# A change to a kernel

A Trainium2 kernel in raw Bass. Each change is traced through the code before it is run; then its result is given, and at the end why.

## The inputs

From the reference program:

~~~python
D_MODEL = 1024
BATCH = 1
SEQ = 512
DEPTH = 2
ROPE_THETA = 10000.0
QBLOCK = 128
NORM_EPS = 1e-6
NEG_INF = -1e30
MLA_HEADS = 8
MLA_Q_LORA = 384
MLA_KV_LORA = 256
MLA_NOPE = 64
MLA_ROPE = 32
MLA_V = 64
SWA_HEADS = 8
SWA_KV_HEADS = 2
SWA_HD = 64
SWA_WINDOW = 128
DIFF_HEADS = 4
DIFF_HD = 64
FOX_HEADS = 8
FOX_HD = 64
FORGET_BIAS_MEAN = 3.0
EVEN_WIDTH = MLA_HEADS * MLA_V + SWA_HEADS * SWA_HD
ODD_WIDTH = DIFF_HEADS * 2 * DIFF_HD + FOX_HEADS * FOX_HD
EVEN_SPLITS = [MLA_Q_LORA, MLA_KV_LORA, MLA_ROPE, SWA_HEADS * SWA_HD,
               SWA_KV_HEADS * SWA_HD, SWA_KV_HEADS * SWA_HD, EVEN_WIDTH]
ODD_SPLITS = [DIFF_HEADS * 2 * DIFF_HD, DIFF_HEADS * 2 * DIFF_HD, DIFF_HEADS * 2 * DIFF_HD,
              FOX_HEADS * FOX_HD, FOX_HEADS * FOX_HD, FOX_HEADS * FOX_HD, FOX_HEADS, ODD_WIDTH]
EVEN_IN = sum(EVEN_SPLITS)
ODD_IN = sum(ODD_SPLITS)
N_MIXERS = 2
CONV_WIDTH = 31
HGRN_HEADS = 8
HGRN_DK = D_MODEL // HGRN_HEADS
CHUNK = 64
D_FF = 4 * D_MODEL
def setup_inputs(seed=0):
    out = dict(first_inputs(seed))
    for name, value in second_inputs(seed + 1).items():
        if name != "x":
            out[name + "_2"] = value
    return out
def setup_inputs(seed=0):
    import zlib
    import numpy as np
    out = dict(_drawn_inputs(seed))
    spreads = {}
    factors = {'b_ada': 2.865,
     'g_pre': 4.902,
     'g_post': 6.233,
     'ev_q_norm': 8.0,
     'ev_kv_norm': 8.0,
     'ev_sinks': 8.0,
     'od_subln': 34.402,
     'norm1_g_2': 4.009,
     'ada_b_2': 2.728,
     'conv_dw_b_2': 21.962,
     'conv_ln_g_2': 5.139,
     'conv_ln_b_2': 43.147,
     'hgrn_lb_logits_2': 8.0,
     'hgrn_gn_g_2': 6.204,
     'norm2_g_2': 4.842}
    for name, (base, spread) in spreads.items():
        noise = np.random.default_rng([zlib.crc32(name.encode()), seed]).standard_normal(out[name].shape)
        drawn = base * np.exp(spread * noise) if base else spread * noise
        out[name] = __import__('jax').numpy.asarray(drawn.astype(out[name].dtype))
    for name, factor in factors.items():
        out[name] = (out[name] * factor).astype(out[name].dtype)
    return out
~~~

## The kernel

This version passes the check below. Parts that the changes do not touch are left out, as marked.

~~~python
import itertools
import numpy as np
import concourse.bass as bass
from concourse import mybir
from contextlib import ExitStack
F32, F32R, BF16, U8 = mybir.dt.float32, mybir.dt.float32r, mybir.dt.bfloat16, mybir.dt.uint8
ALU, ACT, AX = mybir.AluOpType, mybir.ActivationFunctionType, mybir.AxisListType
P, S, D = 128, 512, 1024
C = D // P
NT = S // P
RING = 4
RAW_RING = 3
AHEAD = RING - 1
ADA_RING = 2
ADA_FIRST = 16
# ... lines 16 to 18 left out
TAPS = 31
PAD = TAPS // 2
FF_GROUP = 8
def columns(parts):
    at, where = 0, {}
    for name, n in parts:
        where[name] = (at, n)
        at += n
    return where, at
VECTORS, NV = columns([
# ... lines 29 to 35 stand in the diff
def shape_tables():
    t = np.zeros((P, NTAB), np.float32)
    def put(name, a):
        at, n = TABLES[name]
        t[:a.shape[0], at:at + n] = a
    put("ident", np.eye(P, dtype=np.float32))
    put("ones", np.ones((P, P), np.float32))
    p64 = np.zeros((P, P), np.float32)
# ... lines 44 to 74 left out
def chunked(v):
    v = np.asarray(v).reshape(-1, P)
    return v.T
def pack_vectors(I):
    v = np.zeros((P, NV), np.float32)
    def put(name, a):
        at, n = VECTORS[name]
        v[:a.shape[0], at:at + n] = a
    for l in (0, 1):
        put(f"b_ada{l}", chunked(I["b_ada"][l])); put(f"ada_b{l}", chunked(I["ada_b_2"][l]))
    put("g_pre", chunked(I["g_pre"])); put("g_post", chunked(I["g_post"]))
    put("q_norm", chunked(I["ev_q_norm"])); put("kv_norm", chunked(I["ev_kv_norm"]))
    put("sinks", np.broadcast_to(I["ev_sinks"].reshape(1, 8), (P, 8)))
    put("forget", I["od_forget_bias"].reshape(8, 1))
    put("lam", np.broadcast_to(I["od_lambda"].reshape(1, 256), (P, 256)))
    put("subln", chunked(I["od_subln"]))
    put("norm1", chunked(I["norm1_g_2"])); put("norm2", chunked(I["norm2_g_2"]))
    put("dw_w", I["conv_dw_w_2"][0].reshape(TAPS, 8, P).transpose(2, 1, 0).reshape(P, 8 * TAPS))
# ... lines 93 to 98 stand in the diff
    return w[:, col:col + m].reshape(k, P, m).transpose(1, 0, 2).reshape(P, k * m)
def weight_tiles(I):
    ev, od, hg, ci = I["ev_w_in"][0], I["od_w_in"][0], I["hgrn_w_in_2"][0], I["conv_w_in_2"][0]
    out = []
    out += [tile_of(ev, c) for c in (0, 128, 256, 384, 512, 576)]
    out += [tile_of(ev, 672 + 128 * j) for j in (4, 5, 0, 1, 2, 3)]
    out += [tile_of(ev, 1440 + 128 * j) for j in (4, 5, 6, 7, 0, 1, 2, 3)]
    out += [tile_of(I["ev_w_uq"][0], 96 * h, 96) for h in range(8)]
# ... lines 107 to 115 left out
    for l in (0, 1):
# ... lines 117 to 120 left out
        else:
            for h in range(8):
                out += [tile_of(hg, 1024 * part + 128 * h) for part in range(5)]
            out += [tile_of(I["hgrn_w_out_2"][0], 128 * j) for j in range(8)]
        for g in range(4):
            out += [tile_of(I["mlp_w1_2"][l], 1024 * g + 128 * j) for j in range(8)]
            out += [tile_of(I["mlp_w2_2"][l][1024 * g:1024 * (g + 1)], 128 * j) for j in range(8)]
    full = np.zeros((len(out), P, D), np.float32)
    for n, t in enumerate(out):
        full[n, :, :t.shape[1]] = t
    return full
# ... lines 132 to 137 stand in the diff
    return np.ascontiguousarray(np.broadcast_to(np.stack([I["c"][0], I["c_2"][0]])[None], (P, 2, D)))
N_TILES = 20 + 16 + 16 + 33 + 8 + 24 + 64 + 48 + 64
N_ADA = 144
PARTITION_END = 229344
class Signal:
    def __init__(self, sem):
        self.sem, self.total = sem, 0
    def take(self, n):
        m = Mark(self.sem, self.total)
        self.total += n
        return m
class Mark:
    def __init__(self, sem, base):
        self.sem, self.base = sem, base
    def at(self, k, less=0):
        return k + (self.base - less)
def build(nc, x_in, vec_in, tab_in, mask_in, w_in, ada_in, cond_in, out):
    ctx = ExitStack()
    with ctx:
        sems = {}
        free_places = {"a_split": 2, "glu": 2}
        def signal(name):
            if name not in sems:
                sems[name] = Signal(ctx.enter_context(nc.semaphore(name)))
                sems[name].total = free_places.get(name, 0)
            return sems[name]
        def sb(name, shape, dt=F32):
            return ctx.enter_context(nc.sbuf_tensor(name, shape, dt))
        XT = sb("xT", [P, C, S])
        hh_at = (nc.sbuf_base + 31) // 32 * 32
        hl_at = hh_at + 4 * C * S
        HH, HL = sb("h_hi", [P, C, S], F32R), sb("h_lo", [P, C, S], F32R)
        assert nc.sbuf_base == hl_at + 4 * C * S
        RAW = sb("w_raw", [P, RAW_RING, D])
        WH, WL = sb("w_hi", [P, RING, D], F32R), sb("w_lo", [P, RING, D], F32R)
# ... lines 173 to 175 left out
        MOD, MODRAW = sb("mod", [P, N_ADA]), sb("mod_sums", [P, N_ADA])
        COND = sb("cond", [P, D])
        GAIN = sb("gains", [P, 64])
# ... lines 179 to 184 left out
        def view(kb, shape, size=None):
            n = int(np.prod(shape))
            a = AR[:, int(kb * 256):int(kb * 256) + n]
            if len(shape) == 1:
                return a
            names = "abcd"[:len(shape)]
            return a.rearrange(f"p ({' '.join(names)}) -> p {' '.join(names)}", **{names[i]: shape[i] for i in range(len(shape))})
        def place_at(name, offset, shape, dt=F32):
            return nc.alloc_sbuf_tensor_at(name, shape, dt, offset=offset)
        bank = [ctx.enter_context(nc.psum_tensor(f"bank{i}", [P, S], F32)) for i in range(8)]
        def vec(name, i=0, n=1):
            at, _ = VECTORS[name]
            return VEC[:, at + i:at + i + n]
# ... lines 198 to 204 left out
        first_ada = [ctx.enter_context(nc.semaphore(f"first_ada{i}")) for i in range(ADA_FIRST // 2)]
        cond_in_sbuf = ctx.enter_context(nc.semaphore("cond_in_sbuf"))
        x_here = Mark(ctx.enter_context(nc.semaphore("x_here")), 0)
        ones_here = Mark(ctx.enter_context(nc.semaphore("ones_here")), 0)
        vectors_in = ctx.enter_context(nc.semaphore("vectors_in"))
# ... lines 210 to 214 left out
        ada_summed = ctx.enter_context(nc.semaphore("ada_summed"))
        out_sent = ctx.enter_context(nc.semaphore("out_sent"))
        class Own:
            def __init__(self, name):
                self.sem, self.n = ctx.enter_context(nc.semaphore(name)), 0
# ... lines 220 to 234 left out
        def after(mark, k):
            return Mark(mark.sem, mark.base + k)
        next_tile = [0]
        tile_width = []
        bank_read = {}
# ... lines 240 to 243 left out
        def ada_next(tiles):
            places = {}
            for t in tiles:
                if ada_given[0] < N_ADA:
                    places[t] = (ada_given[0],)
                    ada_given[0] += 1
            return places
        class Stage:
            steps = 1
            def pe(self, e): pass
            def act(self, e): pass
            def dve(self, e): pass
            def pool(self, e): pass
            def pe_step(self, e, i): self.pe(e)
            def act_step(self, e, i): self.act(e)
# ... lines 259 to 266 stand in the diff
                self.lo = lo if callable(lo) else lambda k: lo[:, k, :]
                next_tile[0] += count
                tile_width.extend([K * M] * count)
                if isinstance(chunks, Mark):
                    chunks = [after(chunks, k) for k in range(K)]
                self.dve_work, self.chunks = dve_work, chunks
                self.ready, self.evac, self.who = ready, evac, evac_engine
                self.free = signal("evacuated_" + evac_engine).take(count)
                self.banks, self.before = [banks[t % len(banks)] for t in range(count)], []
                for t, b in enumerate(self.banks):
                    self.before.append(bank_read.get(b))
                    bank_read[b] = (self.free.sem, self.free.at(t + 1))
            def matmuls(self, t, ks):
                slot, o = (self.n0 + t) % RING, bank[self.banks[t]][0:self.M, :]
                for k in ks:
                    cols = slice(k * self.M, (k + 1) * self.M)
                    nc.tensor.matmul(o, WH[:, slot, cols], self.hi(k), start=(k == 0), stop=False)
                    nc.tensor.matmul(o, WH[:, slot, cols], self.lo(k), start=False, stop=False)
                    last = nc.tensor.matmul(o, WL[:, slot, cols], self.hi(k), start=False, stop=(k == self.K - 1))
                return last
            def place_of(self, i):
                t, p = i // self.parts, i % self.parts
# ... lines 289 to 294 stand in the diff
                            free_bank(pe, self.before[t])
                        if t == 0 and self.chunks[k]:
                            pe.wait_ge(self.chunks[k].sem, self.chunks[k].at(1))
                        last = self.matmuls(t, (k,))
                        if k == self.K - 1:
                            last.then_inc(tile_done, 1)
            def pe_step(self, pe, i):
                t, p = self.place_of(i)
# ... lines 303 to 313 left out
                for k in range(p * self.K // self.parts, (p + 1) * self.K // self.parts):
                    if self.chunks and t == 0 and self.chunks[k]:
                        pe.wait_ge(self.chunks[k].sem, self.chunks[k].at(1))
                    last = self.matmuls(t, (k,))
                if p == self.parts - 1:
                    last.then_inc(tile_done, 1)
# ... lines 320 to 334 left out
            def dve_step(self, dve, i):
                t, p = self.place_of(i)
                for t in range(self.outer) if i == 0 else (t,):
                    self.dve_tile(dve, t, p)
# ... lines 339 to 351 left out
        class Interleaved(Project):
            def pe_part(self, pe, t, part):
                n = self.n0 + t
                if part == 0:
                    pe.wait_ge(*lower_half(n))
                    free_bank(pe, self.before[t])
                last = self.matmuls(t, range(part * self.K // 4, (part + 1) * self.K // 4))
                if part == 3:
                    last.then_inc(tile_done, 1)
            def act_part(self, act, t):
                n = self.n0 + t
                self.evacuate(act, t)
                split_hi(act, n + AHEAD)
            def dve_part(self, dve, t):
                split_lo(dve, self.n0 + t + AHEAD)
        def plain_evac(dst, at, func=ACT.Copy, rows=slice(0, P)):
            place = dst if callable(dst) else lambda k: dst[:, k, :]
            def evac(eng, b, t, j, half, free):
# ... lines 370 to 399 stand in the diff
        class ModBias(Stage):
            def __init__(self, first, end):
                self.first, self.end, self.read = first, end, signal("mod_ready").take(1)
            def dve(self, dve):
                dve.wait_ge(ada_summed, self.end)
                n = self.end - self.first
                nc.vector.tensor_tensor(MOD[:, self.first:self.end], MODRAW[:, self.first:self.end], vec("b_ada0", self.first, n), ALU.add).then_inc(self.read.sem, 1)
                dve.wait_ge(self.read.sem, self.read.at(1))
        def norm_scratch(kb):
            return view(kb, (2, S)), view(kb + 4, (2, S)), view(kb + 8, (2, S)), view(kb + 12, (S,)), view(kb + 14, (S,))
        class Norm(Stage):
            def __init__(self, src, n, gain, bias, hi, lo, at, scratch_kb=16, ready=(), out=None, add=None, func=None, layer=False, sums=4, scratch=None):
# ... lines 412 to 422 left out
                bank_read[sums] = (self.std.sem, self.std.at(1))
                self.before_mean = bank_read.get(6)
                if layer:
                    bank_read[6] = (self.mean_ready.sem, self.mean_ready.at(1))
            def pe_step(self, pe, k):
                if k == 0:
                    for m, c in self.ready:
                        pe.wait_ge(m.sem, m.at(c))
                    free_bank(pe, self.before)
                    if self.layer:
                        free_bank(pe, self.before_mean)
                        for c in range(self.n):
                            nc.tensor.matmul(bank[6][:], ones, self.src(c), start=(c == 0), stop=(c == self.n - 1)).then_inc(self.sq_used.sem, 1)
                if k < self.n:
                    pe.wait_ge(self.sq_ready.sem, self.sq_ready.at(k + 1))
                    nc.tensor.matmul(self.bank[:], ones, self.sq[:, k % 2, :], start=(k == 0), stop=(k == self.n - 1)).then_inc(self.sq_used.sem, 1)
            def act_step(self, act, i):
# ... lines 440 to 458 left out
                    nc.scalar.activation(self.rstd[:], self.bank[:], ACT.Sqrt, bias=vec("eps"), scale=1.0 / (P * self.n)).then_inc(self.std.sem, 1)
                elif self.out is None and i <= 2 * self.n:
# ... lines 461 to 464 left out
                    t, hi = self.t[:, k % 2, :], self.hi[:, self.at + k, :]
# ... lines 466 to 472 left out
            def dve_step(self, dve, i):
# ... lines 474 to 488 left out
                if self.out is not None:
# ... lines 490 to 493 left out
                    if self.addto is None:
                        nc.vector.scalar_tensor_tensor(dst, self.src(k), self.gain(k), self.rstd[:], ALU.mult, ALU.mult).then_inc(self.t_ready.sem, 1)
                    else:
# ... lines 497 to 500 left out
                        nc.vector.tensor_tensor(dst, self.addto(k), self.t[:, k % 2, :], ALU.add).then_inc(self.t_ready.sem, 1)
                    return
                if k < self.n:
                    if k >= 2:
                        dve.wait_ge(self.split.sem, self.split.at(k - 1))
                    gain = 1.0 if self.func else self.gain(k)
                    nc.vector.scalar_tensor_tensor(self.t[:, k % 2, :], self.src(k), gain, self.rstd[:], ALU.mult, ALU.mult).then_inc(self.t_ready.sem, 1)
                if k >= 1:
                    j = k - 1
                    dve.wait_ge(self.h_ready.sem, self.h_ready.at(j + 1))
                    hi, lo = self.hi[:, self.at + j, :], self.lo[:, self.at + j, :]
                    if self.func or not self.bias:
                        h = self.h if self.func else self.t
                        nc.vector.tensor_tensor(lo, h[:, j % 2, :], hi.bitcast(F32), ALU.subtract).then_inc(self.split.sem, 1)
                    else:
                        nc.vector.scalar_tensor_tensor(lo, self.t[:, j % 2, :], self.bias(j), hi.bitcast(F32), ALU.add, ALU.subtract).then_inc(self.split.sem, 1)
        stat_column = itertools.cycle((96, 104, 112, 120))
        class TokenNorm(Stage):
            def __init__(self, src, n, gain, made, added=0, hi=None, lo=None, bias=None, out=None, add=None, func=None, centered=False, scratch_kb=16, banks=(4, 5), mod=None):
                self.src = src if callable(src) else lambda k: src[:, k, :]
                self.n, self.gain, self.added, self.hi, self.lo, self.bias = n, gain, added, hi, lo, bias
# ... lines 522 to 528 stand in the diff
                self.summed, self.rooted = signal("squares_summed").take(self.groups), signal("rooted").take(6 if centered else 2)
                self.spread, self.normed = signal("root_spread").take(1), signal("normed").take(n)
                self.h_ready, self.split = signal("gained").take(0 if out else n), signal("h_split").take(0 if out else n)
                self.banks = banks[:2 if centered else 1]
                self.before = [bank_read.get(b) for b in self.banks]
                for b in self.banks:
                    bank_read[b] = (self.normed.sem, self.normed.at(n))
                at = next(stat_column)
                self.root, self.mean = STAT[:, at:at + NT], STAT[:, at + NT:at + 2 * NT]
            def sum_block(self, to, rows, first):
                for j in range(NT):
                    last = nc.tensor.matmul(bank[self.banks[0]][:, to + j:to + j + 1], rows[:, j * P:(j + 1) * P], ones[:, 0:1],
                                            start=(first and j == 0), stop=True, skip_group_check=True)
                return last
            def pe_step(self, pe, i):
# ... lines 544 to 547 left out
                if m and i == n - 1:
                    pe.wait_ge(self.added_up.sem, self.added_up.at(m - 1))
                    self.sum_block(0, self.total, True).then_inc(self.summed.sem, 1)
# ... lines 551 to 559 left out
                elif i == n:
                    pe.wait_ge(self.rooted.sem, self.rooted.at(6 if self.centered else 2))
                    for b, columns in zip(self.banks, (self.root, self.mean)):
                        for j in range(NT):
                            last = nc.tensor.matmul(bank[b][:, j * P:(j + 1) * P], columns[:, j:j + 1].to_broadcast([P, P]), ident, start=True, stop=True)
                    last.then_inc(self.spread.sem, 1)
            def act_step(self, act, i):
# ... lines 567 to 579 left out
                        nc.scalar.activation(self.root, self.root, ACT.Sqrt, bias=vec("eps"), scale=1.0).then_inc(self.rooted.sem, 1)
                    else:
                        act.wait_ge(self.summed.sem, self.summed.at(self.groups))
                        nc.scalar.activation(self.root, bank[self.banks[0]][:, 0:NT], ACT.Sqrt, bias=vec("eps"), scale=1.0 / (P * n)).then_inc(self.rooted.sem, 1)
                    if self.func:
                        nc.scalar.activation(STAT[:, 95:96], vec("zero"), self.func)
                elif self.out is None and i <= 2 * n:
# ... lines 587 to 590 left out
                    t, hi = self.t[:, k % 2, :], self.hi[:, k, :]
# ... lines 592 to 598 left out
            def dve_step(self, dve, i):
# ... lines 600 to 630 left out
            def add_scaled(self, dve, k):
# ... lines 632 to 644 left out
                nc.vector.tensor_tensor(self.out(k), self.addto(k), self.t[:, k % 2, :], ALU.add).then_inc(self.normed.sem, 1)
            def scale(self, dve, k):
                if k == 0:
                    dve.wait_ge(self.spread.sem, self.spread.at(1))
                if k < self.n:
                    if k >= 2:
                        dve.wait_ge(self.split.sem, self.split.at(k - 1))
                    t, root = self.t[:, k % 2, :], bank[self.banks[0]][:]
                    if self.centered:
                        dve_done(nc.vector.tensor_tensor(t, self.src(k), root, ALU.mult))
                        dve.wait_ge(dve_done.sem, dve_done.n)
                        nc.vector.tensor_tensor(t, t, bank[self.banks[1]][:], ALU.add).then_inc(self.normed.sem, 1)
                    else:
                        nc.vector.scalar_tensor_tensor(t, self.src(k), self.gain(k), root, ALU.mult, ALU.mult).then_inc(self.normed.sem, 1)
                if k >= 1:
                    j = k - 1
                    dve.wait_ge(self.h_ready.sem, self.h_ready.at(j + 1))
                    hi, lo = self.hi[:, j, :], self.lo[:, j, :]
                    if self.func:
                        nc.vector.tensor_tensor(lo, self.h[:, j % 2, :], hi.bitcast(F32), ALU.subtract).then_inc(self.split.sem, 1)
                    else:
                        nc.vector.scalar_tensor_tensor(lo, self.t[:, j % 2, :], self.bias(j), hi.bitcast(F32), ALU.add, ALU.subtract).then_inc(self.split.sem, 1)
# ... lines 667 to 671 left out
        class Do(Stage):
            def __init__(self, pe=None, act=None, dve=None, pool=None):
                self._pe, self._act, self._dve, self._pool = pe, act, dve, pool
            def pool(self, e):
                if self._pool: self._pool(e)
            def pe(self, e):
                if self._pe: self._pe(e)
            def act(self, e):
# ... lines 680 to 690 stand in the diff
        def first_lo(pool):
            for n in range(AHEAD):
                split_lo(pool, n)
        def setup_dve(dve):
            dve.wait_ge(inputs_in, 32)
            for i, name in enumerate(("ident", "causal", "before")):
                nc.vector.tensor_copy(BM[:, i, :], tab(name)).then_inc(consts_ready.sem, 1)
            nc.vector.tensor_copy(MASKS[:].rearrange("p a b c -> p (a b c)"), view(64, (2 * len(LEVELS) * P,))).then_inc(consts_ready.sem, 1)
# ... lines 699 to 702 left out
        def second_cond_act(act):
            act.wait_ge(cond_in_sbuf, 32)
            nc.scalar.activation(COND[:], COND[:], ACT.Silu).then_inc(cond_ready.sem, 1)
        class Tokens(Stage):
            def __init__(self, items, ready=(), banks=(6, 7)):
                self.items, self.ready, self.banks, self.steps = items, ready, banks, len(items)
                self.done, self.copied = signal("v_transposed").take(len(items)), signal("v_copied").take(len(items))
                self.before = []
                for i in range(len(items)):
                    b = banks[i % len(banks)]
                    self.before.append(bank_read.get(b))
                    bank_read[b] = (self.copied.sem, self.copied.at(i + 1))
            def pe_step(self, pe, i):
# ... lines 716 to 725 left out
                for t in range(NT):
                    last = nc.tensor.transpose(b[:, t * w:(t + 1) * w], src[:, t * P:(t + 1) * P], tab("ident", slice(p0, p0 + w), p0, w))
                last.then_inc(self.done.sem, 1)
# ... lines 729 to 733 left out
        class Rope(Stage):
            def __init__(self, items, perm, cos, sin, t1, t2, ready=(), banks=(4, 5)):
                self.items, self.perm, self.cos, self.sin, self.t1, self.t2, self.ready = items, perm, cos, sin, t1, t2, ready
                self.banks, self.steps = banks, len(items)
                self.rotated, self.roped = signal("rotated").take(len(items)), signal("roped").take(len(items))
                self.before = []
                for i in range(len(items)):
                    b = banks[i % len(banks)]
                    self.before.append(bank_read.get(b))
                    bank_read[b] = (self.roped.sem, self.roped.at(i + 1))
            def pe_step(self, pe, i):
                if i == 0:
                    for m, k in self.ready:
                        pe.wait_ge(m.sem, m.at(k))
                z, rows, made = self.items[i]
                if made:
                    pe.wait_ge(made.sem, made.at(1))
                free_bank(pe, self.before[i])
                n = rows.stop - rows.start
                b = bank[self.banks[i % len(self.banks)]]
                nc.tensor.matmul(b[rows, :], tab(self.perm, rows, rows.start, n), z, start=True, stop=True).then_inc(self.rotated.sem, 1)
            def dve_step(self, dve, i):
# ... lines 756 to 769 left out
        class Copies(Stage):
            def __init__(self, items, on="pool"):
                self.items, self.on, self.steps = items, on, len(items)
                self.copied = signal("keys_copied_" + on).take(len(items))
# ... lines 774 to 779 left out
            def dve_step(self, dve, i):
                if self.on == "dve":
                    dst, src, made = self.items[i]
                    for m in made:
                        dve.wait_ge(m.sem, m.at(1))
                    if i:
                        dve.wait_ge(self.copied.sem, self.copied.at(i))
                    nc.vector.tensor_copy(dst, src).then_inc(self.copied.sem, 1)
        class Attention(Stage):
            TURN, SUM = 2, 3
            def __init__(self, heads, scale, finish, e, pt, ready=(), window=False, sink=None, forget=None, lam=None, dv=64, made=None):
# ... lines 791 to 809 left out
            def pe_step(self, pe, u):
                U = len(self.units)
# ... lines 812 to 858 left out
            def act_step(self, act, u):
                U = len(self.units)
# ... lines 861 to 882 left out
            def dve_step(self, dve, u):
                U = len(self.units)
# ... lines 885 to 940 left out
        class Keep:
            split = None
            def __init__(self, place):
                self.place = place
            def take(self, dve, g, read):
                nc.vector.tensor_copy(self.place(g), bank[7][:]).then_inc(read.sem, 1)
        class Gated:
            def __init__(self, n, gates, tmp, hi, lo, gated):
                self.gates, self.tmp, self.hi, self.lo, self.gated = gates, tmp, hi, lo, gated
                self.done = signal("out_split").take(n)
            def take(self, dve, g, read):
                dve.wait_ge(self.gated.sem, self.gated.at(g + 1))
                if g:
                    dve.wait_ge(self.done.sem, self.done.at(g))
                nc.vector.scalar_tensor_tensor(self.tmp[:], bank[7][:], 0.5, self.gates(g), ALU.mult, ALU.mult).then_inc(read.sem, 1)
                dve.wait_ge(read.sem, read.at(g + 1))
            def split(self, dve, g):
                dve_done(nc.vector.tensor_copy(self.hi(g), self.tmp[:]))
                dve.wait_ge(dve_done.sem, dve_done.n)
                nc.vector.tensor_tensor(self.lo(g), self.tmp[:], self.hi(g).bitcast(F32), ALU.subtract).then_inc(self.done.sem, 1)
        def weave(*tracks):
            order = []
            for n, (stage, start, every, *span) in enumerate(tracks):
                first, end = span or (0, stage.steps)
                order += [(start + every * (i - first), n, i, stage) for i in range(first, end)]
            for _, _, i, stage in sorted(order, key=lambda o: o[:3]):
                schedule.append((stage, i))
        def gate_gain(l):
            ready = signal("gains").take(1)
            def dve(d):
                nc.vector.tensor_tensor(GAIN[:, 8:16], MOD[:, 24 * l + 16:24 * l + 24], vec("g_post", 8 * l, 8), ALU.mult).then_inc(ready.sem, 1)
                d.wait_ge(ready.sem, ready.at(1))
            return Do(None, None, dve)
        def mod_gain(l):
            at = 24 * l
            ready = signal("gains").take(1)
            def dve(d):
                nc.vector.scalar_tensor_tensor(GAIN[:, 0:8], MOD[:, at + 8:at + 16], 1.0, vec("g_pre", 8 * l, 8), ALU.add, ALU.mult).then_inc(ready.sem, 1)
# ... lines 979 to 982 left out
        class GateProject(Project):
            def __init__(self, count, K, M, hi, lo, place, **more):
                self.place, self.turned_on = place, signal("gate_tanh").take(count)
                Project.__init__(self, count, K, M, hi, lo, [], self.times, evac_engine="dve", **more)
            def times(self, dve, b, t, j, half, free):
                dve.wait_ge(self.turned_on.sem, self.turned_on.at(t + 1))
                nc.vector.scalar_tensor_tensor(self.place(t), self.place(t), 1.0, b[:], ALU.add, ALU.mult).then_inc(free.sem, 1)
            def act_step(self, act, i):
                Project.act_step(self, act, i)
                t, p = i // self.parts, i % self.parts
                if t and (p == 1 or t == self.count):
# ... lines 994 to 1006 stand in the diff
                      ready=[(after(a1.free, 3), 2)], sums=7)
            tv = Tokens([(Z[:, SV, :], 0, P, VS, after(a1.free, SV))], banks=(6,))
            whole = slice(0, P)
            r2 = Rope([(Z[:, z, :], whole, after(a1.free, z)) for z in (SK, SQ, SQ + 1, SQ + 2, SQ + 3)], "perm64", "cos64", "sin64", view(44, (S,)), view(46, (S,)))
            keys = Copies([(Z[0:64, SV, :], Z[0:64, SK, :], (r2.roped, tv.copied)), (Z[64:128, SV, :], Z[0:64, SK, :], ()),
                           (Z[0:64, SK, :], Z[64:128, SK, :], ())], on="dve")
            weave((a1, 2, 1), (Do(constants_pe, None, setup_dve), 3.1, 1), (nq, 3.2, 1, 0, 4), (nk, 6.4, 1, 0, 3), (r2, 7.3, 1, 0, 1), (tv, 8.4, 1), (keys, 8.5, 0.1), (r2, 9.3, 1, 1, 5))
# ... lines 1014 to 1023 left out
            E, PT = [view(48 + 2 * r, (S,)) for r in range(4)], [view(56, (S,)), view(80, (S,))]
# ... lines 1025 to 1032 left out
            Y = lambda k: places[k][0][:, places[k][1], :]
# ... lines 1034 to 1038 left out
            def add(eng, b, t, j, half, free):
                nc.vector.tensor_tensor(Y(t), b[:], Y(t), ALU.add).then_inc(free.sem, 1)
# ... lines 1041 to 1047 left out
        def odd_norm(made):
            gains = mod_gain(1)
            return TokenNorm(XT, C, lambda k: GAIN[:, k:k + 1], made, hi=HH, lo=HL, bias=lambda k: MOD[:, 24 + k:25 + k], banks=(5,)), gains
        class HeadNorm(Stage):
            def __init__(self, items, gates, hi, lo, scale, sq, tmp, sums, ready, gated, free):
                self.items, self.gates, self.hi, self.lo, self.scale, self.sq, self.tmp = items, gates, hi, lo, scale, sq, tmp
                n = len(items)
                self.n, self.steps, self.ready, self.gated, self.free = n, 3 * n + 1, ready, gated, free
                self.squared, self.summed, self.rooted = signal("head_squared").take(n), signal("head_summed").take(n), signal("head_rooted").take(2)
                self.spread, self.scaled, self.split = signal("head_spread").take(n), signal("head_scaled").take(n), signal("head_split").take(n)
                self.bank, self.before = bank[sums], bank_read.get(sums)
                bank_read[sums] = (self.scaled.sem, self.scaled.at(n))
                self.root = STAT[:, 48:48 + NT * n]
            def pe_step(self, pe, i):
# ... lines 1062 to 1064 left out
                if i < n:
                    pe.wait_ge(self.squared.sem, self.squared.at(i + 1))
                    for j in range(NT):
                        last = nc.tensor.matmul(self.bank[:, NT * i + j:NT * i + j + 1], self.sq[i % 2][:, j * P:(j + 1) * P], ones[:, 0:1], start=True, stop=True)
                    last.then_inc(self.summed.sem, 1)
                elif n < i <= 2 * n:
# ... lines 1071 to 1074 left out
                    for j in range(NT):
                        last = nc.tensor.matmul(self.bank[:, j * P:(j + 1) * P], self.root[:, NT * k + j:NT * k + j + 1].to_broadcast([P, P]), ident, start=True, stop=True)
# ... lines 1077 to 1087 left out
                    nc.scalar.activation(self.root, self.bank[:, 0:NT * n], ACT.Sqrt, bias=vec("eps"), scale=1.0 / P).then_inc(self.rooted.sem, 1)
            def dve_step(self, dve, i):
# ... lines 1090 to 1093 left out
                elif n < i <= 2 * n:
                    k = i - n - 1
                    src, gain = self.items[k]
# ... lines 1097 to 1111 left out
        class Split(Stage):
            def __init__(self, src, n, hi, lo, ready):
                self.src, self.n, self.hi, self.lo, self.ready = src, n, hi, lo, ready
                self.high, self.split = signal("o_hi").take(n), signal("o_split").take(n)
# ... lines 1116 to 1125 left out
        def odd_layer(n1):
            G, Z = view(0, (8, S)), view(16, (25, S))
# ... lines 1128 to 1165 left out
            E, PT = [view(2 * r, (S,)) for r in range(6)], [view(12, (S,)), view(14, (S,))]
# ... lines 1167 to 1183 left out
            Y = view(50, (8, S))
# ... lines 1185 to 1246 left out
            def __init__(self, U, Y, diagonals, glu, on_pe, banks=(4, 5)):
                self.U, self.Y, self.diagonals, self.glu, self.on_pe, self.banks = U, Y, diagonals, glu, on_pe, banks
                self.steps = 2 * C
                self.ends = list(itertools.accumulate(TAPS - n + 1 for n in on_pe))
                self.taps, self.diagonal, self.summed = signal("taps").take(self.ends[-1]), signal("tap_diagonals").take(C), signal("taps_summed").take(C)
                self.before = [bank_read.get(b) for b in banks]
                for c in (C - 2, C - 1):
                    bank_read[banks[c % 2]] = (self.taps.sem, self.taps.at(self.ends[c]))
                self.made = [Mark(self.taps.sem, self.taps.base + self.ends[c] - 1) for c in range(C)]
# ... lines 1256 to 1294 left out
        def conv_layer(n1):
            W = S + 2 * PAD
            U, Y, SG = view(0, (8, W)), view(18, (8, S)), view(36, (2, S))
# ... lines 1298 to 1322 left out
        class Gates(Stage):
            def __init__(self, h, buf, projected, woven):
                self.h, self.buf, self.projected, self.woven = h, buf, projected, woven
                self.gated, self.mixed, self.logged = signal("gate_sigmoid").take(2), signal("gate_mixed").take(2), signal("gate_logged").take(2)
                self.kmul = signal("k_scaled").take(2)
            def act(self, act):
                B, K, Q, GF = (self.buf[k] for k in "B K Q GF".split())
# ... lines 1330 to 1349 left out
                    nc.vector.tensor_scalar(self.buf["K"][:, d, :], self.buf["K"][:, d, :], om, None, ALU.mult).then_inc(self.kmul.sem, 1)
# ... lines 1351 to 1355 left out
            def __init__(self, head, SQ, R, T):
                self.head, self.SQ, self.R, self.T = head, SQ, R, T
                self.squared, self.summed, self.rooted, self.applied = (signal(k).take(1) for k in ("o_squared", "o_square_summed", "o_square_read", "o_applied"))
                self.scaled = signal("o_rstd").take(1)
# ... lines 1360 to 1366 left out
                nc.scalar.activation(self.R, bank[4][:], ACT.Ln, bias=vec("eps"), scale=1.0 / P).then_inc(self.rooted.sem, 1)
# ... lines 1368 to 1374 left out
        class HgrnHead(Stage):
            def __init__(self, h, buf, gates, tokens, last_norm, weave=None):
                self.h, self.gates, self.tokens, self.last_norm, self.weave = h, gates, tokens, last_norm, weave
                self.Q, self.K, self.B, self.VT, self.A, self.AX = buf["Q"], buf["K"], buf["B"], buf["VT"], buf["A"], buf["AX"]
                self.DX, self.X, self.QS, self.KE, self.E2, self.OS, self.ET = (buf[k] for k in ("DX", "X", "QS", "KE", "E2", "OS", "ET"))
                self.dx, self.ex = signal("decay_ready").take(16), signal("decay_exp").take(18)
                self.x_ready, self.scored, self.picked = signal("level_ready").take(16), signal("level_scored").take(20), signal("level_picked").take(16)
                self.ax, self.pv = signal("cross_ready").take(4), signal("pv_done").take(2)
                self.summed = signal("o_copied").take(1)
                self.o_ready = signal("o_ready").take(1)
# ... lines 1385 to 1461 left out
            def dve(self, dve):
                def order3(a, c):
                    return a.rearrange("p (b c) -> p b c", c=c)
                for d in range(2):
                    B = self.B[:, d, :]
# ... lines 1467 to 1509 left out
                    for l, m in enumerate(LEVELS):
# ... lines 1511 to 1521 left out
                        if self.last_norm and (d, l) == (0, 2):
                            norm, dst, gain, gate = self.last_norm
# ... lines 1524 to 1557 left out
        def hgrn(n1):
            shared = dict(A=view(28, (S,)), DX=view(30, (2, S)), X=view(34, (2, S)), QS=view(38, (6 * P,)), KE=view(41, (S,)),
                          E2=view(43, (S,)), AX=view(45, (6 * P,)), VT=view(48, (NT, P)), OS=view(50, (S,)), ET=STAT[:, 90:94])
            T, SQ, R = view(52, (S,)), view(54, (S,)), view(56, (S,))
# ... lines 1562 to 1565 left out
            def head_evac(buf):
                places = [buf["Q"], buf["B"][:, 0, :], buf["B"][:, 1, :], buf["VF"], buf["GF"]]
                def evac(eng, b, t, j, half, free):
# ... lines 1569 to 1595 left out
            last = (norm.applied, 1)
            so = run(Split(OH, C, HH, HL, ready=[last]))
            pr = Project(8, C, P, HH, HL, [], residual(96 + 16), evac_engine="dve", chunks=so.split, outer=3)
            n2, gains = second_norm(1, 1, pr.free, added=6)
            weave((pr, 2, 1), (gains, 2.1, 1), (n2, 3.2, 0.2, 0, 3), (n2, 4.2, 1, 3, 8), (n2, 8.3, 1, 8, 9))
            return n2
        final = mlp(1, hgrn(mlp(0, conv_layer(odd_layer(even_layer())))))
# ... lines 1603 to 1605 left out
        def _(sp):
            def weight(n):
                raw = n % RAW_RING
                if n >= RAW_RING:
                    sp.wait_ge(*lower_half(n - RAW_RING))
                sp.dma_start(RAW[:, raw, 0:tile_width[n]], w_in[n, :, 0:tile_width[n]]).then_inc(arrived[raw], 16)
            def modulation(a):
                place = a - ADA_FIRST
                slot = place % ADA_RING
                if place >= ADA_RING:
# ... lines 1616 to 1624 stand in the diff
                    weight(g - 2)
            sp.dma_start(TAB[:, 2 * P:], tab_in[:, 2 * P:]).then_inc(inputs_in, 16)
            sp.dma_start(view(64, (2 * len(LEVELS) * P,)), mask_in).then_inc(inputs_in, 16)
            ada_behind = {s.n0 + t: a for s, i in schedule if i == 0 and isinstance(s, Project) for t, tiles in s.ada.items() for a in tiles}
            order = [ada_behind[n] for n in sorted(ada_behind)]
            assert order == list(range(ADA_FIRST, N_ADA))
            for a in range(ADA_FIRST, ADA_FIRST + ADA_RING):
                modulation(a)
            for n in range(N_TILES):
# ... lines 1634 to 1636 left out
                if a == 47:
                    sp.wait_ge(ada_summed, 48)
                    sp.dma_start(COND[:], cond_in[:, 1, :]).then_inc(cond_in_sbuf, 16)
                if a is not None and a + ADA_RING < N_ADA:
                    modulation(a + ADA_RING)
            for k in range(C):
                sp.wait_ge(final.normed.sem, final.normed.at(k + 1))
                sp.dma_start(out[k * P:(k + 1) * P, :], XT[:, k, :]).then_inc(out_sent, 16)
            sp.wait_ge(out_sent, 16 * C)
# ... lines 1646 to 1665 left out
def kernel(**inputs):
    import concourse.bacc as _bacc
    from concourse.bass_utils import run_bass_kernel_spmd as _run
    I = {k: np.ascontiguousarray(v) for k, v in inputs.items()}
# ... lines 1670 to 1684 left out
~~~

## The check

Each version is built for the chip and then run in the instruction-level simulator with its race detector on. The run must end, and the outputs must be finite and agree with the reference within bounds. A version can fail by a data race, a semaphore race, a deadlock, NaN or inf, wrong values, a read of memory that it has not written, or a refusal by the build. The simulator fills memory that was never written with NaN and refuses most reads of bytes that still belong to an earlier tile. The race detector takes semaphore waits and drains, with what follows from them, as order. Queue order serves between TensorE's matmuls and transposes, except in the row-tile case below; on another engine it does not order a compute instruction's write after an earlier compute instruction's read, whatever the distance. It also counts as data races, when nothing orders them, two engines on one PSUM bank and 32-partition quadrant, reads included; two matmuls from different row tiles of one tiling mode into one bank and quadrant; and two Pool instructions in which different Q7 cores both read or both write the same 16 partitions, the cores being counted from each operand's start partition. A wait on an engine's compute instruction covers its earlier compute instructions. Most reads of SBUF or PSUM bytes last written under another tensor's name are refused, padding included.

## Change 1, to the kernel above

~~~diff
--- before.py
+++ after.py
@@ -29,7 +29,7 @@
     ("b_ada0", 24), ("b_ada1", 24), ("ada_b0", 48), ("ada_b1", 48),
     ("g_pre", 16), ("g_post", 16), ("q_norm", 3), ("kv_norm", 2), ("sinks", 8), ("forget", 1),
     ("lam", 256), ("subln", 1), ("norm1", 16), ("norm2", 16), ("dw_w", TAPS * 8), ("dw_b", 8),
-    ("ln_g", 8), ("ln_b", 8), ("lb", 16), ("gn", 8), ("final", 8), ("eps", 1), ("zero", 1)])
+    ("ln_g", 8), ("ln_b", 8), ("lb", 16), ("gn", 8), ("final", 8), ("eps", 1), ("zero", 1), ("cond", 8)])
 TABLES, NTAB = columns([("ident", P), ("ones", P), ("perm64", P), ("perm96", P), ("causal", P),
                         ("before", P), ("cos64", S), ("sin64", S), ("cos96", S),
                         ("sin96", S)])
@@ -93,6 +93,7 @@
     put("dw_b", chunked(I["conv_dw_b_2"])); put("ln_g", chunked(I["conv_ln_g_2"])); put("ln_b", chunked(I["conv_ln_b_2"]))
     put("lb", chunked(I["hgrn_lb_logits_2"])); put("gn", chunked(I["hgrn_gn_g_2"])); put("final", chunked(I["final_g_2"]))
     put("eps", np.full((P, 1), EPS, np.float32))
+    put("cond", chunked(I["c"][0]))
     return v
 def tile_of(w, col, m=P):
     k = w.shape[0] // P
@@ -132,6 +133,8 @@
 def ada_tiles(I):
     first = [j for k in range(C) for j in (k, C + k)] + list(range(2 * C, 24))
     out = [I["w_ada"][l][:, 128 * j:128 * j + 128].T for l in (0, 1) for j in (first if l == 0 else range(24))]
+    for k in range(C):
+        out[2 * k + 1] = tile_of(I["w_ada"][0], 128 * (C + k))
     out += [I["ada_w_2"][l][:, 128 * j:128 * j + 128].T for l in (0, 1) for j in range(48)]
     return np.ascontiguousarray(np.stack(out))
 def cond_rows(I):
@@ -259,8 +262,8 @@
             def dve_step(self, e, i): self.dve(e)
             def pool_step(self, e, i): self.pool(e)
         class Project(Stage):
-            def __init__(self, count, K, M, hi, lo, ready, evac, evac_engine="act", dve_work=None, chunks=None, ada=None, banks=(0, 1, 2, 3), parts=1, outer=1):
-                self.ada, self.parts, self.outer = ada or {}, parts, outer
+            def __init__(self, count, K, M, hi, lo, ready, evac, evac_engine="act", dve_work=None, chunks=None, ada=None, banks=(0, 1, 2, 3), parts=1, outer=1, ahead=None):
+                self.ada, self.parts, self.outer, self.ahead = ada or {}, parts, outer, ahead
                 self.steps = count * parts + (1 if parts > 1 else 0) - (outer - 1)
                 self.n0, self.count, self.K, self.M = next_tile[0], count, K, M
                 self.hi = hi if callable(hi) else lambda k: hi[:, k, :]
@@ -289,6 +292,8 @@
                 return (t + self.outer - 1 if i else 0), p
             def first_tiles(self, pe):
                 for k in range(self.K):
+                    if self.ahead:
+                        self.ahead(pe, k)
                     for t in range(self.outer):
                         if k == 0:
                             pe.wait_ge(*lower_half(self.n0 + t))
@@ -370,30 +375,51 @@
                 nc.scalar.activation(place(t + at)[rows, :], b[rows, :], func).then_inc(free.sem, 1)
             return evac
         class FirstAda(Stage):
-            def __init__(self):
-                self.steps = C
-                self.read = signal("mod_ready").take(C)
-                self.gained = signal("gains").take(C)
-            def dve_step(self, dve, k):
+            def __init__(self, numbers):
+                self.steps, self.numbers = 2 * C, numbers
+                self.scaled = signal("first_scales").take(C)
+                self.plus_one = signal("mod_ready").take(1)
+                for b in numbers:
+                    bank_read[b] = (ada_summed, 2 * C)
+            def pe_part(self, pe, k):
+                if k == 0:
+                    pe.wait_ge(cond_ready.sem, cond_ready.at(2))
+                pe.wait_ge(first_ada[k], 16)
+                if k >= 2:
+                    pe.wait_ge(ada_summed, 2 * k - 2)
+                for j in range(C):
+                    last = nc.tensor.matmul(bank[self.numbers[k % 2]][:, k:k + 1], first_tiles[:, 2 * k + 1, j * P:(j + 1) * P], vec("cond", j),
+                                            start=(k < 2 and j == 0), stop=True, skip_group_check=True)
+                last.then_inc(self.scaled.sem, 1)
+            def pe_step(self, pe, k):
+                if k == 0:
+                    self.pe_part(pe, 0)
+            def ahead(self, pe, k):
+                if k + 1 < C:
+                    self.pe_part(pe, k + 1)
+            def dve_step(self, dve, i):
+                k = i // 2
+                if i % 2:
+                    self.gain(dve, k)
+                    return
                 if k == 0:
                     dve.wait_ge(cond_ready.sem, cond_ready.at(1))
                     dve.wait_ge(vectors_in, 16)
+                    nc.vector.tensor_scalar(GAIN[:, 8:16], vec("b_ada0", C, C), 1.0, None, ALU.add).then_inc(self.plus_one.sem, 1)
+                    dve.wait_ge(self.plus_one.sem, self.plus_one.at(1))
                 dve.wait_ge(first_ada[k], 16)
-                for part in range(2):
-                    t, to = 2 * k + part, C * part + k
-                    nc.vector.tensor_tensor_reduce(first_tiles[:, t, :], first_tiles[:, t, :], COND[:], 1.0, 0.0, ALU.mult, ALU.add,
-                                                   MODRAW[:, to:to + 1]).then_inc(ada_summed, 1)
+                nc.vector.tensor_tensor_reduce(first_tiles[:, 2 * k, :], first_tiles[:, 2 * k, :], COND[:], 1.0, vec("b_ada0", k), ALU.mult, ALU.add,
+                                               MOD[:, k:k + 1]).then_inc(ada_summed, 1)
+            def gain(self, dve, k):
+                dve.wait_ge(self.scaled.sem, self.scaled.at(k + 1))
+                nc.vector.tensor_scalar(GAIN[:, k:k + 1], bank[self.numbers[k % 2]][:, k:k + 1], GAIN[:, 8 + k:9 + k], vec("g_pre", k), ALU.add, ALU.mult).then_inc(ada_summed, 1)
                 dve.wait_ge(ada_summed, 2 * k + 2)
-                nc.vector.tensor_tensor(MOD[:, k:C + k + 1:C], MODRAW[:, k:C + k + 1:C], vec("b_ada0", k, C + 1)[:, ::C], ALU.add).then_inc(self.read.sem, 1)
-                dve.wait_ge(self.read.sem, self.read.at(k + 1))
-                nc.vector.tensor_scalar(GAIN[:, k:k + 1], MOD[:, C + k:C + k + 1], 1.0, vec("g_pre", k), ALU.add, ALU.mult).then_inc(self.gained.sem, 1)
-                dve.wait_ge(self.gained.sem, self.gained.at(k + 1))
         first_tiles = view(0, (ADA_FIRST, D))
         def ada_tile(dve, a):
             place = a - ADA_FIRST
             slot = place % ADA_RING
             if a == 48:
-                dve.wait_ge(cond_ready.sem, cond_ready.at(2))
+                dve.wait_ge(cond_ready.sem, cond_ready.at(3))
             dve.wait_ge(ada_arrived[slot], 16 * (place // ADA_RING + 1))
             nc.vector.tensor_tensor_reduce(ADA[:, slot, :], ADA[:, slot, :], COND[:], 1.0, 0.0, ALU.mult, ALU.add,
                                            MODRAW[:, a:a + 1]).then_inc(ada_summed, 1)
@@ -522,7 +548,7 @@
                 self.out, self.addto, self.func, self.centered, self.mod = out, add, func, centered, mod
                 self.made = [after(made, k) for k in range(n)] if isinstance(made, Mark) else made
                 self.sq, self.t, self.h = view(scratch_kb, (2, S)), view(scratch_kb + 4, (2, S)), view(scratch_kb + 8, (2, S))
-                self.total = view(scratch_kb + 12, (S,))
+                self.total = view(scratch_kb + 12, (S,)) if added else None
                 self.steps = 2 * n + 2
                 self.squared, self.added_up = signal("squared").take(n), signal("squares_added").take(max(added - 1, 0))
                 self.groups = n - added + (1 if added else 0)
@@ -680,11 +706,13 @@
                 if self._act: self._act(e)
             def dve(self, e):
                 if self._dve: self._dve(e)
-        cond_ready = signal("cond_ready").take(2)
+        cond_ready = signal("cond_ready").take(3)
         consts_ready = signal("consts_ready").take(4)
         def setup_act(act):
             act.wait_ge(cond_in_sbuf, 16)
             nc.scalar.activation(COND[:], COND[:], ACT.Silu).then_inc(cond_ready.sem, 1)
+            act.wait_ge(vectors_in, 16)
+            nc.scalar.activation(vec("cond", 0, 8), vec("cond", 0, 8), ACT.Silu).then_inc(cond_ready.sem, 1)
         def first_hi(act):
             for n in range(AHEAD):
                 split_hi(act, n)
@@ -994,13 +1022,14 @@
                     act.wait_ge(tile_done, self.n0 + t + RING)
                     nc.scalar.activation(self.place(t - 1), bank[self.banks[t - 1]][:], ACT.Tanh, scale=0.5).then_inc(self.turned_on.sem, 1)
         def even_layer():
-            n1 = Norm(XT, C, lambda k: GAIN[:, k:k + 1], lambda k: MOD[:, k:k + 1], HH, HL, 0,
-                      scratch=(view(72, (2, S)), view(76, (2, S)), None, view(80, (S,)), None), ready=[(x_here, 16), (ones_here, 16)])
-            weave((n1, -1, 0.1, 0, C), (FirstAda(), 0, 1), (n1, 1.5, 1, C, C + 1), (Do(act=first_hi, pool=first_lo), 1.6, 1), (n1, 2.6, 0.75, C + 1, 2 * C + 2))
+            n1 = TokenNorm(XT, C, lambda k: GAIN[:, k:k + 1], [after(x_here, 15)] * C, hi=HH, lo=HL, bias=lambda k: MOD[:, k:k + 1], scratch_kb=72)
+            first = FirstAda((5, 6))
+            weave((Do(pe=lambda pe: pe.wait_ge(ones_here.sem, 16), act=lambda act: act.wait_ge(vectors_in, 16)), -2, 1), (n1, -1, 0.1, 0, C), (n1, 0.2, 1, C, C + 1),
+                  (first, 0, 0.5), (n1, 0.55, 1, C + 1, 2 * C + 1), (Do(act=first_hi, pool=first_lo), 1.6, 1), (n1, 7.6, 1, 2 * C + 1, 2 * C + 2))
             G, Q, KV, Z = view(0, (8, S)), view(16, (8, S)), view(32, (8, S)), view(48, (12, S))
             VM, VS, tmp = view(72, (NT, 8, 64)), view(80, (NT, P)), view(82, (S,))
             KR, SK, SV, SQ = 5, 6, 7, 8
-            a1 = Project(12, C, P, HH, HL, [], plain_evac(Z, 0), chunks=n1.split, ada=ada_next(range(12)), outer=3)
+            a1 = Project(12, C, P, HH, HL, [], plain_evac(Z, 0), chunks=n1.split, ada=ada_next(range(12)), outer=3, ahead=first.ahead)
             nq = Norm(Z[:, 0:3, :], 3, lambda k: vec("q_norm", k), None, HH, HL, 0, scratch=(view(16, (2, S)), view(20, (2, S)), None, view(28, (S,)), None),
                       ready=[(a1.free, 3)], sums=6)
             nk = Norm(Z[:, 3:5, :], 2, lambda k: vec("kv_norm", k), None, HH, HL, 4, scratch=(view(24, (2, S)), view(72, (2, S)), None, view(30, (S,)), None),
@@ -1616,9 +1645,9 @@
                     sp.wait_ge(ada_summed, a - ADA_RING + 1)
                 sp.dma_start(ADA[:, slot, :], ada_in[a, :, :]).then_inc(ada_arrived[slot], 16)
             sp.dma_start(COND[:], cond_in[:, 0, :]).then_inc(cond_in_sbuf, 16)
-            sp.dma_start(XT[:], x_in.rearrange("(c p) s -> p c s", p=P)).then_inc(x_here.sem, 16)
             sp.dma_start(VEC[:], vec_in).then_inc(vectors_in, 16)
             sp.dma_start(TAB[:, 0:2 * P], tab_in[:, 0:2 * P]).then_inc(ones_here.sem, 16)
+            sp.dma_start(XT[:], x_in.rearrange("(c p) s -> p c s", p=P)).then_inc(x_here.sem, 16)
             for g in range(ADA_FIRST // 2):
                 sp.dma_start(first_tiles[:, 2 * g:2 * g + 2, :], ada_in[2 * g:2 * g + 2, :, :].rearrange("a p m -> p a m")).then_inc(first_ada[g], 16)
                 if 2 <= g < 2 + RAW_RING:
~~~

### Trace

Step 1. Inventory.
- `VECTORS` gains `("cond", 8)`, and `pack_vectors` fills it with `chunked(I["c"][0])`.
- `ada_tiles` puts `tile_of` layouts in odd places 1, 3, ..., 15.
- `Project` gains an `ahead` hook, called in `first_tiles`.
- `FirstAda` moves its scale half to PE on banks 5 and 6. It uses `first_scales`, `ada_summed`, `GAIN[:, 0:16]` and `MOD[:, 0:8]`.
- `ada_tile` waits `cond_ready.at(3)`. `self.total` becomes None without `added`. `cond_ready` takes 3, and `setup_act` runs a second Silu, in place in VEC.
- `even_layer`: `n1` becomes a `TokenNorm` with scratch at 72 KiB and bank 4, in a new weave; `a1` gets `ahead`.
- SP sends XT after VEC and TAB.

Step 2. Tile layout. `first` is 0, 8, 1, 9, ..., so place 2k+1 held column block C+k, and the replacement covers that same block. `tile_of` gives tile[p, 128j+m] = w[128j+p, 128(C+k)+m], shape [128, 1024]. `vec("cond", j)` holds c[128j+p]. Summed over j, lhsT.T @ rhs yields scale value m of chunk k in partition m, which is the wanted element. Shapes: lhsT [128,128], rhs [128,1], out [128,1], fp32 into PSUM; legal.

Step 3. Is the condition ready for PE? ACT waits `vectors_in` 16, applies Silu to the eight VEC columns and increments `cond_ready` to 2. PE at k=0 waits `cond_ready.at(2)`. Both increments are ACT's, in order, so DVE's wait on 1 means the COND Silu. The second COND load then yields 3, matching `ada_tile`'s wait at a=48. The old value 2 would have been met too early; it was changed.

Step 4. PSUM bits in banks 5 and 6. k=0 goes to bank 5 and k=1 to bank 6, each with start on j=0 only. That start clears the bank's bits in all four quadrants, since M=128. j=1..7 accumulate in column k. k=2 writes column 2 of bank 5 without start: its bit is clear, so j=0 overwrites and the rest add. k=7 uses column 7 of bank 6 likewise. No other start reaches these banks between: `n1` takes `banks[:1]`, bank 4, and `a1` takes 0 to 3.

Step 5. Can PE write a bank while DVE reads it? `pe_part(k)` waits `ada_summed` 2k-2 for k>=2. DVE increments it once for the reduction and once for the gain of each k, so gain k-2 leaves 2(k-2)+2 = 2k-2. For k=2 the value 2 means gain 0 is done with bank 5; for k=7 the value 12 means gain 5 is done with bank 6. Gain k-1 reads the other bank. Gain k waits `scaled.at(k + 1)`, and no further matmul enters its bank before that gain ends. This stays disjoint.

Step 6. Deadlock question, PE against DVE. PE order: wait `ones_here`, eight square sums, `pe_part(0)`, the root spread, then `a1.first_tiles`. At k=0: `ahead` issues `pe_part(1)`, then the lower-half wait of tile 0, then split 0. DVE order by weave keys: reduce 0 (0), norm step 8 (0.2), gain 0 (0.5), scale(0) (0.55), reduce 1 (1.0), gain 1 (1.5), scale(1) (1.55), which also splits chunk 0. Gain 1 needs `pe_part(1)`, issued before PE blocks on split 0. Middle, k=4: PE issues `pe_part(5)` after `ada_summed` 8 (gain 3), then waits split 4, made in scale(5) at 5.55 after gain 5 at 5.5. Gain 5 needs exactly that part 5. Last: at k=7 `ahead` does nothing, and scale(8) at 7.6 supplies split 7.

Step 7. The weight splits sit in the same cycle. ACT reaches `first_hi` at 1.6, after norm step 10 at 1.55. That ACT step needs the second `normed`, from scale(1), which needs gain 1 and so `pe_part(1)`. `self.ahead(pe, k)` stands before `pe.wait_ge(*lower_half(...))`, so PE has already issued it. SP sends those first three weights with no wait on compute. No cycle.

Step 8. Reads of new MOD and GAIN bytes. `GAIN[:, 8:16]` is b+1, waited through `plus_one`; the gain computes (scale + b + 1) * g_pre, the former formula. `MOD[:, k]` comes from the reduction seeded with `vec("b_ada0", k)`. After gain k, DVE waits `ada_summed` 2k+2 before scale(k) reads `GAIN[:, k]`. ACT's bias read comes after `normed`, which follows that wait. The exact ACT line is left out. The seed is a [P,1] fp32 pointer in place of 0.0; the Vector engine takes such scalars, though the Trainium skill does not describe this builder's argument. `tensor_scalar` takes one PSUM tensor input and two fp32 pointer scalars of equal dtype, which is legal.

Step 9. Lost outputs: `MODRAW[:, 0:16]` and `MOD[:, 8:16]` are no longer written. The printed readers are `mod_gain(1)` from column 24 on, `gate_gain` from 16 on, and `ModBias` over its range, whose call is left out. The old code wrote MOD 0:16 outside `ModBias`, so its range should begin at 16. Total `ada_summed` after the stage is still 16, so SP's and `ada_tile`'s counts hold.

Step 10. `TokenNorm` inputs. `after(x_here, 15)` at 1 gives 16, the full DMA count. `added=0` gives 8 groups; `odd_norm` uses the same form. Root spread uses `ident`; its definition is left out, but `TAB[:, 0:2 * P]` holds ident and ones and PE waits its DMA first. eps is covered by ACT's `vectors_in` wait. DVE's read of XT follows spread, rooted, squared and `x_here` transitively. `self.total` None is used only under `if m` in the printed part.

Step 11. Scratch. sq 72 to 76, t 76 to 80, h 80 to 84 KiB: `tmp` at 82 also ends at 84, so the arena reaches that far. The dropped total would have been 84 to 86. first_tiles ends at 64. The ACT evacuation of `a1` into Z from 48 KiB overlaps places 12 to 15, read by PE and DVE. `tile_done` of tile 0 follows split 7, hence every DVE reduction and gain, and PE's own earlier matmuls. `nk` writing at 72 also comes after that.

Step 12. Later bank users: `bank_read` for 5 and 6 is set to `ada_summed` 16 before `nq` (sums=6), `r2` and `tv` are built. `constants_pe` is left out, but on PE it follows `first_tiles`, whose split 7 wait already covers gains 6 and 7. The STAT cycle shifts by one place; neighbouring norms still take different columns. VEC grows 32 bytes; the total cannot be formed from printed lines.

Step 13. Weighing. No fault stands. The riskiest new access is PE's write into bank 5 or 6 beside DVE's gain reads, closed by `pe.wait_ge(ada_summed, 2 * k - 2)`; the riskiest order is closed by `ahead` preceding the lower-half wait. What remains is the pointer seed of the reduction and unseen lines of `TokenNorm`. The forecast is a pass.

Verdict before the run: it passes the check (chance of passing: 80 in 100).

### Result

The version passed the check. It also gave the right result on a Trainium2 chip.

## Why change 1 passed

A near version failed with a data race:

~~~text
PsumBankConflict: PSUM bank conflict (core 0): DVE READ(bank5) and the earlier PE WRITE(bank5) both use PSUM bank 5, partitions 0-31, and nothing orders them: the earlier instruction is PE instruction #49 and engine DVE is only synchronized with PE instructions through #40.
Prior Instruction I-996 :  PE Matmult out=[dt.float32@bank5_set+1:[[512, 128], [1, 1]]] in=[dt.float32@vectors_set+789:[[793, 128], [1, 1]], dt.float32@arena_set+3584:[[21504, 128], [1, 128]]] start_tensor_calc=False stop_tensor_calc=True tile_size=(128, 128) tile_position=(0, 0) 
[cut]
~~~

From that version to this one:

~~~diff
--- before.py
+++ after.py
@@ -376,16 +376,19 @@
             return evac
         class FirstAda(Stage):
-            def __init__(self, number):
-                self.steps, self.number = 2 * C, number
+            def __init__(self, numbers):
+                self.steps, self.numbers = 2 * C, numbers
                 self.scaled = signal("first_scales").take(C)
                 self.plus_one = signal("mod_ready").take(1)
-                bank_read[number] = (ada_summed, 2 * C)
+                for b in numbers:
+                    bank_read[b] = (ada_summed, 2 * C)
             def pe_part(self, pe, k):
                 if k == 0:
                     pe.wait_ge(cond_ready.sem, cond_ready.at(2))
                 pe.wait_ge(first_ada[k], 16)
+                if k >= 2:
+                    pe.wait_ge(ada_summed, 2 * k - 2)
                 for j in range(C):
-                    last = nc.tensor.matmul(bank[self.number][:, k:k + 1], first_tiles[:, 2 * k + 1, j * P:(j + 1) * P], vec("cond", j),
-                                            start=(k == 0 and j == 0), stop=True, skip_group_check=True)
+                    last = nc.tensor.matmul(bank[self.numbers[k % 2]][:, k:k + 1], first_tiles[:, 2 * k + 1, j * P:(j + 1) * P], vec("cond", j),
+                                            start=(k < 2 and j == 0), stop=True, skip_group_check=True)
                 last.then_inc(self.scaled.sem, 1)
             def pe_step(self, pe, k):
@@ -410,5 +413,5 @@
             def gain(self, dve, k):
                 dve.wait_ge(self.scaled.sem, self.scaled.at(k + 1))
-                nc.vector.tensor_scalar(GAIN[:, k:k + 1], bank[self.number][:, k:k + 1], GAIN[:, 8 + k:9 + k], vec("g_pre", k), ALU.add, ALU.mult).then_inc(ada_summed, 1)
+                nc.vector.tensor_scalar(GAIN[:, k:k + 1], bank[self.numbers[k % 2]][:, k:k + 1], GAIN[:, 8 + k:9 + k], vec("g_pre", k), ALU.add, ALU.mult).then_inc(ada_summed, 1)
                 dve.wait_ge(ada_summed, 2 * k + 2)
         first_tiles = view(0, (ADA_FIRST, D))
@@ -1021,5 +1024,5 @@
         def even_layer():
             n1 = TokenNorm(XT, C, lambda k: GAIN[:, k:k + 1], [after(x_here, 15)] * C, hi=HH, lo=HL, bias=lambda k: MOD[:, k:k + 1], scratch_kb=72)
-            first = FirstAda(5)
+            first = FirstAda((5, 6))
             weave((Do(pe=lambda pe: pe.wait_ge(ones_here.sem, 16), act=lambda act: act.wait_ge(vectors_in, 16)), -2, 1), (n1, -1, 0.1, 0, C), (n1, 0.2, 1, C, C + 1),
                   (first, 0, 0.5), (n1, 0.55, 1, C + 1, 2 * C + 1), (Do(act=first_hi, pool=first_lo), 1.6, 1), (n1, 7.6, 1, 2 * C + 1, 2 * C + 2))
~~~

The weakest place is PE filling scale columns while DVE reads earlier ones. `first_tiles` calls `self.ahead(pe, k)` before its own waits, so at k=0 `pe_part(1)` can be issued before gain 0 has ended. At later k, PE has already waited for split k-1, which by the trace's schedule DVE makes in scale(k), after gain k.

In the near version all eight columns share one bank, and its `pe_part` waits for no gain. PE instruction #49 writes bank 5 at column 1 from `vectors_set+789` and `arena_set+3584`. That is j=4 of `pe_part(1)`: 3584 = 3·1024 + 4·128. By count, 32 square-sum matmuls and 8 of `pe_part(0)` make 40, 4 root spreads make 44, and j=4 is #49. DVE is synchronized only through #40, so its read is likely gain 0.

The passing version sends even k to bank 5 and odd k to bank 6, which takes part 1 out of the bank that gain 0 reads, and `pe.wait_ge(ada_summed, 2 * k - 2)` states outright that part k comes after gain k-2, an order that the wait for split k-2 already implies. Before that gain the count is at most 2k-3. With `start=(k < 2 and j == 0)`, each bank's bits are cleared once, before any column there holds a sum.

The deciding rule is the check's, repeated in the message: two engines on one PSUM bank and quadrant need an order, whatever the columns. The Trainium skill's page on PSUM calls this a hardware error as well. The near version on a chip: not run.

The trace in hindsight. The forecast was right. Step 5 decided it; its values 2 for k=2 and 12 for k=7 recount correctly. Steps 6 and 7 rightly find no cycle. Step 13 is wrong to say that `pe.wait_ge(ada_summed, 2 * k - 2)` alone closes the access: part 1 has no such wait, and the second bank is what keeps it apart from gain 0.

Step 9 is false in "`mod_gain(1)` from column 24 on": its printed read is `MOD[:, at + 8:at + 16]` with at=24, so columns 32 to 39. Column 24 is read by the bias in `odd_norm`. The conclusion stands.

Steps 6, 7, 8, 10 and 12 rest partly on left-out lines of `TokenNorm`, the definition of `ident`, and `constants_pe`; step 9 rests on the unseen range of `ModBias`. The pass settles for the simulator that these, the pointer seed of the reduction and the VEC space cause no failure. The given chip result shows right values there.

To carry over. When small matmuls are issued ahead of another engine's reads of earlier columns, check order per PSUM bank and quadrant, not per column. With two alternating banks, check that part k waits for the reader of part k-2, and that this wait closes no cycle.
